# A change to a kernel

A Trainium2 kernel in raw Bass. Each change is traced through the code before it is run; then its result is given, and at the end why.

## The inputs

From the reference program:

~~~python
D_MODEL = 1024
BATCH = 1
SEQ = 1024
DEPTH = 1
N_META = 16
GLA_WIDTH = D_MODEL // 2
GLA_HEADS = 4
GLA_DV = GLA_WIDTH // GLA_HEADS
GLA_DK = GLA_DV // 2
GLA_QK = GLA_HEADS * GLA_DK
GATE_RANK = 16
GATE_NORM = 16.0
CHUNK = 64
SUB = 16
CONV_CH = D_MODEL - GLA_WIDTH
CONV_K = 3
D_FF = 4 * D_MODEL
EPS = 1e-6
PROJ_SIZES = (GLA_QK, GLA_QK, GLA_WIDTH, GLA_WIDTH, GATE_RANK, CONV_CH, CONV_CH, CONV_CH)
PROJ_WIDTH = 2 * GLA_QK + 2 * GLA_WIDTH + GATE_RANK + 3 * CONV_CH
_first_inputs = first_inputs
_narrow_inputs = first_inputs
HEAD_DIM = 64
W_FOX = (D_MODEL * 3 // 8) // HEAD_DIM * HEAD_DIM
N_HEADS_FOX = W_FOX // HEAD_DIM
CONV_CH_2 = D_MODEL // 4
W_DIL = D_MODEL - W_FOX - CONV_CH_2
N_HEADS_DIL = W_DIL // HEAD_DIM
DILATION_PAIRS = ((128, 1), (512, 4), (2048, 16))
CONV_K_2 = 31
FFN_CONV_K = 3
D_FF_2 = ((8 * D_MODEL // 3 + 127) // 128) * 128
Q_BLOCK = 128
OFF_QA = 0
OFF_KA = OFF_QA + W_FOX
OFF_VA = OFF_KA + W_FOX
OFF_FA = OFF_VA + W_FOX
def setup_inputs(seed=0):
    out = dict(first_inputs(seed))
    for name, value in second_inputs(seed + 1).items():
        if name != "x":
            out[name + "_2"] = value
    for name, value in third_inputs(seed + 2).items():
        if name != "x":
            out[name + "_3"] = value
    return out
def setup_inputs(seed=0):
    import zlib
    import numpy as np
    out = dict(_drawn_inputs(seed))
    spreads = {}
    factors = {'norm1_pre_3': 3.638, 'norm1_post_3': 3.91, 'b_pool_3': 3.636}
    for name, (base, spread) in spreads.items():
        noise = np.random.default_rng([zlib.crc32(name.encode()), seed]).standard_normal(out[name].shape)
        drawn = base * np.exp(spread * noise) if base else spread * noise
        out[name] = jnp.asarray(drawn.astype(out[name].dtype))
    for name, factor in factors.items():
        out[name] = (out[name] * factor).astype(out[name].dtype)
    return out
~~~

## The kernel

This version passes the check below. Parts that the changes do not touch are left out, as marked.

~~~python
from contextlib import ExitStack
import numpy as np
import concourse.bass as bass
from concourse import mybir
F = mybir.dt.float32
R = mybir.dt.float32r
BF = mybir.dt.bfloat16
U8 = mybir.dt.uint8
ALU = mybir.AluOpType
ACT = mybir.ActivationFunctionType
AX = mybir.AxisListType
MUL, ADD, SUB, MAX, MIN = ALU.mult, ALU.add, ALU.subtract, ALU.max, ALU.min
P = 128
S = 1024
NMETA = 16
# ... lines 16 to 26 stand in the diff
          or n >= 18 and (n - 18) % 12 in range(1, 7) or n == 61]
assert len(EARLY) + len(ROW_AT) == 44
# ... lines 29 to 33 left out
    at = 0
# ... lines 35 to 45 left out
        self.sem, self.step, self.n, self.at = sem, step, 0, {}
    def inc(self, *names):
        self.n += self.step
        for name in names:
            assert self.at.get(name, self.n) == self.n, name
            self.at[name] = self.n
        return self.sem, self.step
# ... lines 53 to 59 left out
    def wait_ge(self, sem, value):
        if value > self.passed.get(sem.name, 0):
            self.passed[sem.name] = value
            self.e.wait_ge(sem, value)
# ... lines 64 to 72 left out
def v3(ap, n):
    return ap.rearrange("p (a b) -> p a b", a=n)
def half(hf):
    return slice(512 * hf, 512 * hf + 512)
# ... lines 77 to 82 left out
    def mlp(up, dn, name_up, name_dn, sizes, pairs=False, aux=(), aux_at=()):
# ... lines 84 to 193 left out
def build(nc, d, out):
    ctx = ExitStack()
    with ctx:
# ... lines 197 to 199 left out
        XO, HO = base, base + 32768
        GO = HO + 65536
        WO = GO + 65536
        RO = WO + 24576
        TO = RO + 4096
        CO = TO + 12288
        def at(name, off, shape, dt=F):
            return nc.alloc_sbuf_tensor_at(name, list(shape), dt, offset=off)
# ... lines 208 to 216 left out
        X = at("X", XO, [P, 8, S])
        HH, HL = at("HH", HO, [P, 8, S], R), at("HL", HO + 32768, [P, 8, S], R)
        GH, GL = at("GH", GO, [P, 8, S], R), at("GL", GO + 32768, [P, 8, S], R)
        raw = [at(f"raw{i}", WO + 4096 * i, [P, 1024]) for i in range(4)]
        wlo = [at(f"wlo{i}", WO + 4096 * i, [P, 1024], R) for i in range(4)]
        whi = [at(f"whi{i}", WO + 16384 + 4096 * i, [P, 1024], R) for i in range(2)]
        RT = at("RT", RO, [P, S])
        T = [at(f"T{i}", TO + 4096 * i, [P, S]) for i in range(3)]
        ps = [ctx.enter_context(nc.psum_tensor(f"ps{i}", [P, 1024], F)) for i in range(3)]
        misc = ctx.enter_context(nc.psum_tensor("ps3", [P, 1024], F))
# ... lines 227 to 246 left out
        pbias, lz, gains = (at("pbias", meta_at, [P, 48]), at("lz", meta_at + 192, [P, 16]),
# ... lines 248 to 283 left out
        FM, SRD = at("FM", HO + 15 * 4096 + 3456, [P, 2, 4, 2]), at("SRD", HO + 15 * 4096 + 3520, [P, 8])
        SRF = at("SRF", HO + 15 * 4096 + 3552, [P, 8])
# ... lines 286 to 324 left out
        msc = nc.dram_tensor("msc", (S, 36), F, kind="Internal").ap()
        csc = nc.dram_tensor("csc", (6, S), F, kind="Internal").ap()
        wl = stream(d)
# ... lines 328 to 336 stand in the diff
        OL = {p: at(f"OL{p}", OAT[p] + 8192, [P, 4, 512], R) for p in OAT}
        OF = {p: at(f"OF{p}", OAT[p] + 8192, [P, 4, 512]) for p in OAT}
        AR = [T[1], RT, T[2]]
        TB = [HF[:, 2:4, half(1)], v3(T[1][:], 2), v3(T[2][:], 2), v3(T[0][:], 2)]
        hsc = nc.dram_tensor("hsc", (32, P, S), F, kind="Internal").ap()
# ... lines 342 to 353 stand in the diff
        def raw_of(name):
            n = int(np.prod(wl[widx[name]][1].shape[1:]))
            return raw[widx[name] % 4][:, 0:n]
        def pair_of(t, n):
            return (f"{t}{2 * n}", f"{t}{2 * n + 1}")
        def part(t, n, p):
            a, b = pair_of(t, n)
            if p in ("p5", "p6", "p3"):
                i = ("p5", "p6", "p3").index(p) + 3 * (n % 2)
                return (HXF[:, i, half(1)], HH[:, i, half(1)]) if i < 4 else (HF[:, i - 4, half(1)], HL[:, i - 4, half(1)])
# ... lines 364 to 381 stand in the diff
                return None
            return FIRST[g + 1] + j, j, g % 2
# ... lines 384 to 395 left out
        slot = {}
# ... lines 397 to 432 left out
        def at_of(name):
            return ac(name) if name in ac.at else dv(name)
        def either(name):
            return po(name) if name in po.at else dv(name)
# ... lines 437 to 455 left out
        def tensor(e):
# ... lines 457 to 482 left out
            def begin(name, hi, lo, toks, nk, k0=0, m=P, ks=None, between=None):
# ... lines 484 to 489 left out
                def step(n):
# ... lines 491 to 499 left out
                    for tok in toks(k0 + k):
                        q.wait_ge(*tok)
# ... lines 502 to 506 left out
                        i = e.matmul(o_[0:m, half(hf)], wlo_[k], hi[k0 + k][:, half(hf)], start=False, stop=last)
                    if last:
# ... lines 509 to 515 stand in the diff
                step = begin(name, hi, lo, toks, nk, **more)
                for n in range(nk):
                    step(n)
            def halves(names, hi, lo, toks, nk, k0=0, between=None, along=False):
                parts = []
                for hf in range(2):
                    order = [(n, k) for k in range(nk) for n in range(len(names))] if along else [(n, k) for n in range(len(names)) for k in range(nk)]
                    for n, k in order:
                        if n == len(parts):
                            parts.append((take(names[n]),) + weights(names[n], nk))
                            q.wait_ge(*po("lo " + names[n]))
                        o_, whi_, wlo_ = parts[n]
                        if between:
                            between(names[n], hf, k)
                        for tok in toks(k0 + k, hf):
                            q.wait_ge(*tok)
                        e.matmul(o_[:, half(hf)], whi_[k], hi[k0 + k][:, half(hf)], start=k == 0, stop=False)
                        e.matmul(o_[:, half(hf)], whi_[k], lo[k0 + k][:, half(hf)], start=False, stop=False)
                        i = e.matmul(o_[:, half(hf)], wlo_[k], hi[k0 + k][:, half(hf)], start=False, stop=k == nk - 1)
                        if k == nk - 1:
                            i.then_inc(*pe.inc(names[n] if hf else names[n] + " h0"))
            def fast(t, n):
                bx, bz, by, bw = corners(t, n)
                bank = {"p1": bx, "p2": bx, "p5": bz, "p3": bz, "p6": by, "p7": by, "p4": bw}
                for j, p in enumerate(PARTS):
                    q.wait_ge(*po(f"{t}lo {n} {p}"))
                    if p == "p2":
                        q.wait_ge(*ac(f"{t}s {n}"))
                    elif p == "p7":
# ... lines 545 to 555 stand in the diff
                        e.matmul(bank[p], wh[:, blk(k)], lo, start=False, stop=False, skip_group_check=True)
                        i = e.matmul(bank[p], wl_[:, blk(k)], hi, start=False, stop=k == 3, skip_group_check=True)
                    freed_ = {"p2": pair_of(t, n)[:1], "p7": pair_of(t, n)[1:]}.get(p, ())
                    i.then_inc(*pe.inc(f"{t}{n} {p}", *freed_))
# ... lines 560 to 566 stand in the diff
                job(f"{DN[t]}{g}_{j}", hhs if g % 2 else ghs, hls if g % 2 else gls, lambda k: [either(f"{DN[t]}l {FIRST[g] + k}")], SIZES[g])
            def sums_half(n, hf, at_, *tok):
                for t in tok:
                    q.wait_ge(*t)
                for b in range(4):
                    i = e.matmul(misc[:, at_ + b:at_ + b + 1], T[2][:, blk(4 * hf + b)], ones[:, 0:1], start=(b == 0), stop=True, skip_group_check=True)
                i.then_inc(*pe.inc(f"{n} ss{hf}"))
            def spread_half(n, hf, o_, *tok):
                for t in tok:
                    q.wait_ge(*t)
                for b in range(4 * hf, 4 * hf + 4):
                    i = e.transpose(o_[:, blk(b)], rms[:, 8 + b:9 + b].broadcast_to([P, P]), ident[:])
                i.then_inc(*pe.inc(f"{n} sp{hf}"))
# ... lines 580 to 639 left out
            hhs, hls = [HH[:, k, :] for k in range(8)], [HL[:, k, :] for k in range(8)]
            ghs, gls = [GH[:, k, :] for k in range(8)], [GL[:, k, :] for k in range(8)]
# ... lines 642 to 645 left out
            def h1(k):
# ... lines 647 to 923 left out
            def side(x):
# ... lines 925 to 948 left out
                else:
                    r_, tok = (SRD, dv("rd r")) if x[0] == "rd" else (SRF, dv(f"rf r{x[1]}"))
# ... lines 951 to 1003 left out
            for n, (what, g, j) in enumerate(mlp_plan("fup", "fdn", SIZES2)):
                if what == "up":
# ... lines 1006 to 1010 left out
                    job(f"fupb{m}", hhs, hls, lambda k: [dv(f"hl4 {k}")], 8,
                        between=None if m else lambda k: k == 5 and spread_misc("n4 sp", one, dv("n4 r1")))
# ... lines 1013 to 1071 left out
            def next_norm(name, hf, k):
                if (name, hf, k) == ("fa1_0", 0, 3):
                    sums_half("nm", 1, 512, dv("nm acc7 h1"), ac("nm sd h0"))
                elif (name, hf, k) == ("fa1_0", 0, 6):
# ... lines 1076 to 1095 stand in the diff
                for b in range(4):
                    i = e.matmul(misc[:, 512 + b:513 + b], t_[:, blk(4 + b)], ones[:, 0:1], start=(b == n_ == 0), stop=True, skip_group_check=True)
            i.then_inc(*pe.inc("nf ss1"))
            spread_half("nf", 1, misc, dv("nf r1 h1"))
        def scalar(e):
# ... lines 1101 to 1104 left out
            def highs(upto):
                while todo and widx[todo[0]] <= upto:
                    name = todo.pop(0)
                    q.wait_ge(*dma[f"w{widx[name] % 4}"](name))
# ... lines 1109 to 1116 stand in the diff
                        q.wait_ge(*pe(f"{t}15 p3"))
                    elif name in ("fdn0_6", "fupa6"):
                        q.wait_ge(*pe("fdn0_3" if name == "fdn0_6" else "fdn0_4"))
                    elif ridx[name] >= 2:
                        q.wait_ge(*pe(ring[ridx[name] - 2]))
                    e.activation(whi_of(name), v3(raw_of(name), 2) if name in SPLIT else raw_of(name), ACT.Copy).then_inc(*ac.inc("hi " + name))
            def behind(name):
                highs(widx[name] + 2)
            def square(n, k, x, *tok):
                for t in tok:
                    q.wait_ge(*t)
                if k == 0:
                    e.activation(T[2][:], x, ACT.Square).then_inc(*ac.inc(f"{n} sq0"))
                else:
                    if k > 2:
                        q.wait_ge(*either(f"{n} acc{k - 2}"))
                    e.activation(T[(k - 1) % 2][:], x, ACT.Square).then_inc(*ac.inc(f"{n} sq{k}"))
            def square_off(n, k, x):
                if k > 1:
                    q.wait_ge(*dv(f"{n} accb{k - 1}"))
                e.activation(ps[slot[n + " sq"]][:] if k else T[2][:], x, ACT.Square).then_inc(*ac.inc(f"{n} sq{k}"))
            def root(n, width, double=False):
                q.wait_ge(*pe(n + (" ssb" if double else " ss")))
                e.activation(rms[:, 0:8], misc[:, 512:520], ACT.Sqrt, scale=1.0 / width, bias=epsc[:]).then_inc(*ac.inc(n + " sd"))
                if double:
                    q.wait_ge(*dv(n + " s2"))
                    e.activation(rms[:, 16:24], rms[:, 16:24], ACT.Sqrt, scale=1.0 / width, bias=epsc[:]).then_inc(*ac.inc(n + " sd2"))
# ... lines 1144 to 1148 left out
            def meta_rows(name):
# ... lines 1150 to 1154 left out
                e.activation(x, misc[0:2 * NMETA, 0:x.shape[1]], ACT.Copy).then_inc(*ac.inc(name + " mt"))
            def meta_out(name, dst, *tok):
# ... lines 1157 to 1159 left out
                e.activation(dst, misc[0:dst.shape[0], 512:512 + dst.shape[1]], ACT.Copy).then_inc(*ac.inc(name + " meta"))
            def logsig(n, zs, bias, o_abs, *tok):
# ... lines 1162 to 1165 left out
                e.activation(o_abs, o_abs, ACT.Exp, scale=-1.0).then_inc(*ac.inc(n + " exp"))
# ... lines 1167 to 1171 left out
            def high(n, x, dst, *tok, scale=1.0):
                for t in tok:
                    q.wait_ge(*t)
                e.activation(dst, x, ACT.Copy, scale=scale).then_inc(*ac.inc(n))
            def operands1(t, g):
                for i in range(4):
                    high(f"{t}o5f {i}", OF["p5"][:, i, :], OF["p5"][:, i, :], dv(f"{t}o5d {i}"), scale=g(i))
                for i in range(4):
                    q.wait_ge(*ac(f"{t}o5f {i}"))
                    high(f"{t}o5h {i}", OF["p5"][:, i, :], OH["p5"][:, i, :])
            def operands2(t, i):
# ... lines 1183 to 1189 stand in the diff
                elif p == "p4":
                    q.wait_ge(*dma[f"w{widx[b] % 4}"](b))
# ... lines 1192 to 1209 stand in the diff
                    e.activation(x, x, ACT.Relu, bias=bias(f)).then_inc(*ac.inc(f"{t}r{f}"))
                    q.wait_ge(*ac.now())
                e.activation(x, x, ACT.Square).then_inc(*ac.inc(f"{t}sq {f}"))
            def high_down(t, f, k, up):
# ... lines 1214 to 1230 stand in the diff
                        elif (n, j) == (15, 4):
                            for k in range(8):
                                q.wait_ge(*pe(f"{t}15 p4" if k < 4 else f"{t}15 p7"))
                                high_down(t, k, k, 0)
                highs(following(t, 0))
                fast_square(t, 15, 1, bias)
                fast_square(t, 15, 0, bias)
# ... lines 1238 to 1243 stand in the diff
                    high_down(t, *next_tile(n)[:2], 1 - next_tile(n)[2])
            highs(0)
            q.wait_ge(*dv("tm"))
            e.activation(HM[:, :, 0, :], TM[:], ACT.Copy).then_inc(*ac.inc("hmh"))
            q.wait_ge(*dma["meta"]("meta"))
            highs(1)
            for n in range(2):
                e.activation(SQM[:, :, n, :], XM[:], ACT.Square).then_inc(*ac.inc("sqm" if n else "sqm0"))
            q.wait_ge(*pe("meta ss"))
            e.activation(st[0:2 * NMETA, 0:1], misc[0:2 * NMETA, 0:1], ACT.Sqrt, scale=1.0 / 1024, bias=epsc[0:2 * NMETA, :]).then_inc(*ac.inc("meta sd"))
# ... lines 1254 to 1638 left out
            def mixed(m, hf=None):
# ... lines 1640 to 1642 left out
                q.wait_ge(*pe(f"wo3{m} h0" if hf == 0 else f"wo3{m}"))
# ... lines 1644 to 1646 left out
                e.activation(t[:, h], o_, ACT.Square).then_inc(*ac.inc(f"nm sq{m}{tag}"))
                e.activation(MIX[:, m, h], o_, ACT.Copy, scale=gains[:, 8 + m:9 + m]).then_inc(*ac.inc(f"mix{m}{tag}", *([] if hf == 0 else [f"free wo3{m}"])))
            def root_half(n, hf, at_):
                q.wait_ge(*pe(f"{n} ss{hf}"))
                e.activation(rms[:, 4 * hf:4 * hf + 4], misc[:, at_:at_ + 4], ACT.Sqrt, scale=1.0 / 1024, bias=epsc[:]).then_inc(*ac.inc(f"{n} sd h{hf}"))
# ... lines 1652 to 1665 left out
            for hf in range(2):
                h = half(hf)
                for k in range(8):
                    high(f"hh6 {k} {hf}", X[:, k, h], HH[:, k, h], either(f"x6 {k} {hf}"), pe("wo37"), scale=gains[:, 16 + k:17 + k])
                    if (k, hf) == (1, 0):
                        mixed(7, 1)
                        highs(widx["fa1_2"])
                    elif (k, hf) == (5, 0):
                        root_half("nm", 1, 512)
                    elif (k, hf) == (7, 1):
                        root_half("nx", 0, 0)
                    t = T[(k - 1) % 2] if k else T[2]
                    if k == 0:
                        q.wait_ge(*pe(f"nm ss{hf}"))
                    elif k > 2:
                        q.wait_ge(*either(f"nx acc{k - 2} h{hf}"))
# ... lines 1682 to 1705 stand in the diff
                down("fa1_", n)
                if g == 0:
                    q.wait_ge(*pe(f"fa2_0_{j}"))
                    q.wait_ge(*dma[f"x{j}"]("spill2"))
                    q.wait_ge(*dv("nx acc7 h1"))
                    e.activation(X[:, j, :], ps[slot[f"fa2_0_{j}"]][:], ACT.Copy).then_inc(*ac.inc(f"fa2_ x0 {j}", f"free fa2_0_{j}"))
                elif g == 4 and 0 < j < 6:
                    on_last7(j - 1)
            for hf in range(2):
                h = half(hf)
                for m in (5, 6, 7):
                    q.wait_ge(*dv(f"fa2_ x4 {m} h{hf}"))
                    q.wait_ge(*dv(f"nf acc{m - 2}" if m < 7 else f"nf acc5 h{hf}"))
                    e.activation(T[(m - 1) % 2][:, h], X[:, m, h], ACT.Square).then_inc(*ac.inc(f"nf sq{m} h{hf}"))
                    e.activation(X[:, m, h], X[:, m, h], ACT.Copy, scale=gains[:, 24 + m:25 + m]).then_inc(*ac.inc(f"xg {m} h{hf}"))
                root_half("nf", hf, 512)
        def vector(e):
            q = Waits(e)
            def tt(o, a, b, op, *names):
                e.tensor_tensor(o, a, b, op).then_inc(*dv.inc(*names))
            def stt(o, a, s_, b, op0, op1, *names):
                e.scalar_tensor_tensor(out=o, in0=a, scalar=s_, in1=b, op0=op0, op1=op1).then_inc(*dv.inc(*names))
            def copy(o, a, *names):
                e.tensor_copy(o, a).then_inc(*dv.inc(*names))
            def by_rt(g, dst, *names):
                q.wait_ge(*pe(g))
                e.tensor_tensor(dst, ps[slot[g]][:], RT[:], MUL).then_inc(*dv.inc("free " + g, *names))
            def low(n, x, g, hi, dst):
                q.wait_ge(*ac(n.replace("hl", "hh")))
                e.scalar_tensor_tensor(out=dst, in0=x, scalar=g, in1=hi.bitcast(F), op0=MUL, op1=SUB).then_inc(*dv.inc(n))
# ... lines 1736 to 1751 left out
            def factors(n, double=False):
                s1, r1, s2_, r2, r12 = (rms[:, 8 * i:8 * i + 8] for i in range(5))
# ... lines 1754 to 1935 left out
            def operands1(t):
                for i in range(4):
                    tt(OF["p5"][:, i, :], X[:, i, half(1)], X[:, i, half(0)], SUB, f"{t}o5d {i}")
            def operands2(t, i, g):
                x = X[:, i + 4, :]
                q.wait_ge(*ac(f"{t}o5f {i}"))
                stt(OF["p6"][:, i, :], x[:, half(1)], g(i + 4), OF["p5"][:, i, :], MUL, SUB, f"{t}o6f {i}")
# ... lines 1943 to 1965 stand in the diff
                tt(b1, b1, a1, SUB, f"{t}s7 {n}")
                q.wait_ge(*dv(f"{t}s5 {n}"))
                tt(s2, s1, a1, SUB, f"{t}s6 {n}")
                q.wait_ge(*dv.now())
                tt(s3, a2, s2, SUB, f"{t}s3 {n}")
            def finish(o, x, hf, bias, *names):
                if bias:
                    tt(o, x, RT[:, half(hf)], MUL, *names)
                else:
# ... lines 1975 to 1985 stand in the diff
                    q.wait_ge(*dv.now())
                    tt(hb[:, 1, :], hb[:, 0, :], bz, ADD, f"{t}c22a {n}")
# ... lines 1988 to 1995 left out
                elif p == "p3":
                    tt(ha[:, 1, :], ha[:, 1, :], bz, ADD, f"{t}c12a {n}", *([f"free {t} xz"] if n == 15 else []))
                    q.wait_ge(*dv.now())
                    finish(ha[:, 1, :], ha[:, 1, :], 1, bias, f"{t}c12 {n}")
            def low_down(t, k):
# ... lines 2001 to 2007 stand in the diff
                    fast_step(t, n, "p7", bias)
                    if n == 15:
                        low_down(t, 1)
# ... lines 2011 to 2020 stand in the diff
                if m:
# ... lines 2022 to 2047 left out
                return col("norm_mlp", k)
            q.wait_ge(*pe("wo7"))
# ... lines 2050 to 2058 stand in the diff
                    fast_sums("up", 2)
                drain("up", f, False)
# ... lines 2061 to 2461 left out
            def fc_gain(k):
                return gains[:, 16 + k:17 + k]
            for k in range(8):
# ... lines 2465 to 2482 stand in the diff
                q.wait_ge(*(dv(f"fa2_ x{g - 1} {j}") if g > 1 else first_copy_x(j)))
                if n < 37:
# ... lines 2485 to 2487 left out
            def last_x(m, hf):
                h = half(hf)
                name = f"fa2_4_{m}"
                q.wait_ge(*pe(name if hf else name + " h0"))
                q.wait_ge(*dv(f"fa2_ x3 {m}"))
                tt(X[:, m, h], ps[slot[name]][:, h], X[:, m, h], ADD, f"fa2_ x4 {m} h{hf}")
            def outputs(hf, *ks):
                h = half(hf)
                q.wait_ge(*pe(f"nf sp{hf}"))
# ... lines 2497 to 2523 left out
        def gpsimd(e):
# ... lines 2525 to 2528 left out
            def lows(upto):
                while todo and widx[todo[0]] <= upto:
                    name = todo.pop(0)
                    q.wait_ge(*ac("hi " + name))
                    if name in SPLIT:
                        e.tensor_tensor(v3(wlo_of(name), 2), v3(raw_of(name), 2), whi_of(name).bitcast(F), SUB).then_inc(*po.inc("lo " + name))
                        continue
                    e.tensor_tensor(wlo_of(name), raw_of(name), whi_of(name).bitcast(F), SUB).then_inc(*po.inc("lo " + name))
            def behind(name):
                lows(widx[name] + 2)
            def tt(o, a, b, op, *names):
                e.tensor_tensor(o, a, b, op).then_inc(*po.inc(*names))
# ... lines 2541 to 2545 left out
            def low(n, x, hi, dst, tok):
                q.wait_ge(*tok)
                tt(dst, x, hi.bitcast(F), SUB, n)
# ... lines 2549 to 2559 left out
            e.memset(v3(T[2][:], 8)[:, :, 0:1], 0.0).then_inc(*po.inc("keep"))
# ... lines 2561 to 2580 left out
            def row_tile(name, vec, *tok):
                w_ = raw_of(name).rearrange("p (k m) -> p k m", k=8)
                q.wait_ge(*dma[f"w{widx[name] % 4}"](name))
# ... lines 2584 to 2595 stand in the diff
                    q.wait_ge(*dv(f"{t}s6 {n}"))
                elif p in ("p2", "p6"):
# ... lines 2598 to 2605 stand in the diff
                    low(f"{DN[t]}l {k}", GF[:, k, :], GH[:, k, :], GL[:, k, :], ac(f"{DN[t]}h {k}"))
# ... lines 2607 to 2622 stand in the diff
                down("up", n)
            behind("gg0")
# ... lines 2625 to 2718 left out
            for n in (1, 3, 5, 7):
                q.wait_ge(*dv(f"mixn {n} 0"))
                tt(X[:, n, half(0)], X[:, n, half(0)], MIX[:, n, half(0)], ADD, f"x6 {n} 0")
                if n == 1:
                    lows(widx["fa1_2"])
# ... lines 2724 to 2732 stand in the diff
            for hf in range(2):
# ... lines 2734 to 2738 left out
        def sync(e):
# ... lines 2740 to 2816 left out
            def spill(t, f, x, *tok):
                for k in tok:
                    q.wait_ge(*k)
                load(f"h{f % 4}", v3(hsc[f], 2), x, f"{t}h {f}")
            def reload(t, f, k, up, *tok):
                for x in tok:
                    q.wait_ge(*x)
# ... lines 2824 to 2849 stand in the diff
                if f in (0, 2):
                    q.wait_ge(*dma["h1" if f == 0 else "h2"]("uph 29" if f == 0 else "uph 30"))
# ... lines 2852 to 2855 left out
            for n in range(40):
                if n > 32:
                    q.wait_ge(*dv(f"dn x4 {n - 33}"))
# ... lines 2859 to 2863 left out
            q.wait_ge(*dv("dn x4 7"))
# ... lines 2865 to 2943 left out
        (pe, ac, dv, po), dma = counts(Draft)
# ... lines 2945 to 2947 left out
        (pe, ac, dv, po), dma = counts(Count)
# ... lines 2949 to 3073 left out
~~~

## The check

Each version is built for the chip and then run in the instruction-level simulator with its race detector on. The run must end, and the outputs must be finite and agree with the reference within bounds. A version can fail by a data race, a semaphore race, a deadlock, NaN or inf, wrong values, a read of memory that it has not written, or a refusal by the build. The simulator fills memory that was never written with NaN and refuses most reads of bytes that still belong to an earlier tile.

## Change 1, to the kernel above

~~~diff
--- before.py
+++ after.py
@@ -16,11 +16,13 @@
 EPS = 1e-6
 FF2 = 2816
 NPAIR = FF2 // 128
-ADAS = [[2 * n, 2 * n + 1] if n < 24 else [] for n in range(40)]
+ADAS = [[2 * n, 2 * n + 1] if n < 8 else [n + 8] if n < 24 else [2 * n - 16, 2 * n - 15] if n < 32 else [] for n in range(40)]
+assert sum(ADAS, []) == list(range(48))
 PARTS = ("p1", "p5", "p6", "p4", "p7", "p2", "p3")
 DN = {"up": "dn", "fa1_": "fa2_"}
-SIZES, FIRST = [8, 8, 8, 4, 4], [0, 8, 16, 24, 28]
-FAST = {f"{t}{f}" for t in DN for f in range(4, 32)}
+SIZES, FIRST = [8, 4, 4, 8, 8], [0, 8, 12, 16, 24]
+ORD = {"up": 2, "fa1_": 3}
+FAST = {f"{t}{f}" for t in DN for f in range(2 * ORD[t], 32)}
 SPLIT = ("dn0_0", "fa2_0_0")
 EARLY = ("qa1", "qa2", "ka0", "ka1")
 ROW_AT = [n for n in range(2, 62) if n < 5 or 14 <= n < 53 and (n - 14) % 12 < 3
@@ -328,9 +330,10 @@
         widx = {name: i for i, (name, ap, sp_) in enumerate(wl)}
         cut = [name for name, ap, sp_ in wl if sp_ and name not in FAST]
         cidx = {name: i for i, name in enumerate(cut)}
-        ring = [name for name in cut if name != "fa1_1" and name not in SPLIT]
+        ring = [name for name in cut if name not in ("fa1_1", "fa1_3", "fa2_4_7") and name not in SPLIT]
         ridx = {name: i for i, name in enumerate(ring)}
         WX = at("WX", RO, [P, 1024], R)
+        WY = at("WY", GO + 16384, [P, 1024], R)
         HXF, HF, GF = unit("HXF", HO, 0, [P, 8, S]), unit("HF", HO, 8, [P, 8, S]), unit("GF", GO, 8, [P, 8, S])
         OAT = {"p4": GO, "p7": GO + 16384, "p5": GO + 32768, "p6": GO + 49152}
         OH = {p: at(f"OH{p}", OAT[p], [P, 4, 512], R) for p in OAT}
@@ -342,12 +345,12 @@
         def whi_of(name):
             n = int(np.prod(wl[widx[name]][1].shape[1:]))
             if name == "fa2_4_7":
-                return whi[ridx[name] % 2][:, n:2 * n]
+                return HL[:, 0, :]
             if name == "fdn0_6":
                 return whi[ridx["fdn0_5"] % 2][:, n:2 * n]
             if name in SPLIT:
                 return HH[:, 0:2, half(1)]
-            return (WX if name == "fa1_1" else whi[ridx[name] % 2])[:, 0:n]
+            return (WX if name == "fa1_1" else WY if name == "fa1_3" else whi[ridx[name] % 2])[:, 0:n]
         def wlo_of(name):
             n = int(np.prod(wl[widx[name]][1].shape[1:]))
             return wlo[widx[name] % 4][:, 0:n]
@@ -364,18 +367,29 @@
             name, h = {"p1": (a, 0), "p2": (a, 1), "p7": (b, 0), "p4": (b, 1)}[p]
             return raw_of(name)[:, half(h)], wlo_of(name)[:, half(h)]
         def wh_of(t, w):
-            return at_whi[(ridx[f"{t}2"] + w % 4 // 2) % 2][w % 2]
+            return at_whi[(ridx[WAS[t][0]] + w % 4 // 2) % 2][w % 2]
         at_whi = [[whi[i][:, half(h)] for h in range(2)] for i in range(2)]
         def operand(p, k):
             if p in OAT:
                 return OH[p][:, k, :], OL[p][:, k, :]
             k, h = {"p1": (k, 0), "p2": (k + 4, 0), "p3": (k + 4, 1)}[p]
             return HH[:, k, half(h)], HL[:, k, half(h)]
+        WAS = {t: [f"{t}{f}" for f in range(2 * ORD[t]) if f"{t}{f}" in ridx][-2:] for t in DN}
         def corners(t, n):
             xz, yw = ps[slot[t + " xz"]], ps[slot[t + " yw"]]
             return xz[:, half(0)], xz[:, half(1)], yw[:, half(0)], yw[:, half(1)]
-        def hidden(n):
-            return TB[2 * (n % 2)], TB[2 * (n % 2) + 1]
+        def hidden(t, n):
+            i = (n - ORD[t]) % 2
+            return TB[2 * i], TB[2 * i + 1]
+        def earlier(t, n, hf):
+            m = ORD[t]
+            if n > m + 1:
+                return 2 * n - 4 + hf
+            return None if (n, hf) == (m, 0) else max(f for f in range(2 * m) if f % 3 == {(m, 1): 1, (m + 1, 0): 2, (m + 1, 1): 0}[n, hf])
+        def last_tx(t):
+            return dma["h0" if ORD[t] == 2 else "h2"](f"{t}h 28" if ORD[t] == 2 else f"{t}h 30")
+        def spilled(t, f):
+            return dma[f"h{f % 4}"](f"{t}h {f}")
         def next_tile(n):
             g, j = divmod(n, 8)
             if g == 4 or j >= SIZES[g + 1]:
@@ -509,7 +523,7 @@
                         i.then_inc(*pe.inc(name))
                     elif (name, n) == ("zu3", 3):
                         i.then_inc(*pe.inc("zu3 late"))
-                    elif n == 3 and name in ("up3", "fa1_3"):
+                    elif n == 3 and name in [pair_of(t, ORD[t] - 1)[1] for t in DN]:
                         i.then_inc(*pe.inc(name + " half"))
                 return step
             def job(name, hi, lo, toks, nk, **more):
@@ -545,11 +559,11 @@
                         q.wait_ge(*dv(f"{t}u2 {n}"))
                     elif p == "p3":
                         q.wait_ge(*dv(f"{t}c22a {n}"))
-                    elif n > 2:
+                    elif n > ORD[t]:
                         q.wait_ge(*dv({"p1": f"{t}c11 {n - 1}", "p5": f"{t}c12a {n - 1}", "p6": f"{t}u3 {n - 1}", "p4": f"{t}c21a {n - 1}"}[p]))
-                    wh, wl_ = wh_of(t, 7 * (n - 2) + j), part(t, n, p)[1]
+                    wh, wl_ = wh_of(t, 7 * (n - ORD[t]) + j), part(t, n, p)[1]
                     for k in range(4):
-                        if n == 2 and p in OAT:
+                        if n == ORD[t] and p in OAT:
                             q.wait_ge(*either(f"{t}o{p[1]}l {k}"))
                         hi, lo = operand(p, k)
                         e.matmul(bank[p], wh[:, blk(k)], hi, start=k == 0 and p not in ("p2", "p7", "p3"), stop=False, skip_group_check=True)
@@ -560,7 +574,7 @@
             def fast_all(t):
                 take(t + " xz")
                 take(t + " yw")
-                for n in range(2, 16):
+                for n in range(ORD[t], 16):
                     fast(t, n)
             def down(t, n):
                 g, j = divmod(n, 8)
@@ -1076,20 +1090,22 @@
                     spread_half("nm", 1, misc, dv("nm r1 h1"))
                 elif (name, hf, k) == ("fa1_0", 1, 4):
                     sums_half("nx", 0, 0, dv("nx acc7 h0"), dv("mixn 7 0"))
+                elif (name, hf, k) == ("fa1_1", 1, 7):
+                    sums_half("nx", 1, 512, dv("nx acc7 h1"), dv("mixn 7 1"))
             halves(["fa1_0", "fa1_1", "fa1_2"], hhs, hls, lambda k, hf: [dv(f"hl6 {k} {hf}")], 8, between=next_norm, along=True)
-            sums_half("nx", 1, 512, dv("nx acc7 h1"), dv("mixn 7 1"))
             spread_half("nx", 0, misc, dv("nx r1 h0"))
-            spread_half("nx", 1, misc, dv("nx r1 h1"))
             def tail(name, hf, k):
                 if (name, hf, k) == ("fa2_4_6", 1, 0):
                     sums_half("nf", 0, 512, dv("nf acc7 h0"))
-                elif (name, hf, k) == ("fa2_4_6", 1, 1):
+                elif (name, hf, k) == ("fa2_4_6", 1, 2):
                     spread_half("nf", 0, misc, dv("nf r1 h0"))
-            job("fa1_3", hhs, hls, lambda k: [], 8)
+            job("fa1_3", hhs, hls, lambda k: [], 8, between=lambda k: k == 2 and spread_half("nx", 1, misc, dv("nx r1 h1")))
+            for f in range(4, 2 * ORD["fa1_"]):
+                job(f"fa1_{f}", hhs, hls, lambda k: [], 8)
             fast_all("fa1_")
             for n in range(37):
                 down("fa1_", n)
-            halves(["fa2_4_5", "fa2_4_6", "fa2_4_7"], ghs, gls, lambda k, hf: [either(f"fa2_l {FIRST[4] + k}")], 4, between=tail)
+            halves(["fa2_4_5", "fa2_4_6", "fa2_4_7"], ghs, gls, lambda k, hf: [either(f"fa2_l {FIRST[4] + k}")], 8, between=tail)
             q.wait_ge(*ac("nf sd h0"))
             for n_, (t_, tok) in enumerate(((T[2], dv("nf acc5 h1")), (T[1], ac("nf sq6 h1")), (T[0], ac("nf sq7 h1")))):
                 q.wait_ge(*tok)
@@ -1109,8 +1125,10 @@
                     t = "up" if name[:2] == "dn" else "fa1_"
                     if name == "fa1_1":
                         q.wait_ge(*dv("zu3"))
+                    elif name == "fa1_3":
+                        q.wait_ge(*pe("sp3"))
                     elif name == "fa2_4_7":
-                        q.wait_ge(*pe("fa2_4_3"))
+                        q.wait_ge(*pe("fa2_3_7"))
                     elif name in SPLIT:
                         q.wait_ge(*pe(f"{t}14 p6"))
                     elif name in ("dn0_1", "dn0_2", "fa2_0_1", "fa2_0_2"):
@@ -1183,7 +1201,7 @@
                 for p in ("p6", "p4", "p7"):
                     high(f"{t}o{p[1]}h {i}", OF[p][:, i, :], OH[p][:, i, :], dv(f"{t}o{p[1]}f {i}"))
             def fast_hi(t, w):
-                n, p = w // 7 + 2, PARTS[w % 7]
+                n, p = w // 7 + ORD[t], PARTS[w % 7]
                 a, b = pair_of(t, n)
                 if p in ("p1", "p2"):
                     q.wait_ge(*dma[f"w{widx[a] % 4}"](a))
@@ -1192,18 +1210,16 @@
                 else:
                     q.wait_ge(*dv(f"{t}s{p[1]} {n}"))
                 if w > 3:
-                    q.wait_ge(*pe(f"{t}{(w - 4) // 7 + 2} {PARTS[(w - 4) % 7]}"))
+                    q.wait_ge(*pe(f"{t}{(w - 4) // 7 + ORD[t]} {PARTS[(w - 4) % 7]}"))
                 else:
-                    q.wait_ge(*pe(f"{t}2" if w < 2 else f"{t}3"))
+                    q.wait_ge(*pe(WAS[t][w // 2]))
                 e.activation(wh_of(t, w), part(t, n, p)[0], ACT.Copy).then_inc(*ac.inc(f"{t}hi {n} {p}"))
-            def spilled(t, f):
-                return dma[f"h{f % 4}"](f"{t}h {f}")
             def fast_s(t, n):
                 q.wait_ge(*pe(f"{t}{n} p1"))
-                q.wait_ge(*spilled(t, 2 * n - 3))
-                e.activation(hidden(n)[1][:, 1, :], corners(t, n)[0], ACT.Copy).then_inc(*ac.inc(f"{t}s {n}"))
+                q.wait_ge(*spilled(t, earlier(t, n, 1)))
+                e.activation(hidden(t, n)[1][:, 1, :], corners(t, n)[0], ACT.Copy).then_inc(*ac.inc(f"{t}s {n}"))
             def fast_square(t, n, hf, bias):
-                x, f = hidden(n)[hf], 2 * n + hf
+                x, f = hidden(t, n)[hf], 2 * n + hf
                 q.wait_ge(*dv(f"{t}c21 {n}" if hf else f"{t}c12 {n}"))
                 q.wait_ge(*dv(f"{t}c22 {n}" if hf else f"{t}c11 {n}"))
                 if bias:
@@ -1214,17 +1230,18 @@
                 x, o = (HF, HH) if up else (GF, GH)
                 high(f"{DN[t]}h {f}", x[:, k, :], o[:, k, :], dma[f"hr{k if up else 8 + k}"](f"{t}hr {f}"))
             def fast_all(t, bias=None):
-                for w in range(4):
+                for w in range(2 if bias else 0, 4):
                     fast_hi(t, w)
-                for n in range(2, 16):
+                m = ORD[t]
+                for n in range(m, 16):
                     for j in range(7):
-                        if 0 < 7 * (n - 2) + j < 95:
-                            fast_hi(t, 7 * (n - 2) + j + 3)
-                        if n > 2 and j == 0:
+                        if 0 < 7 * (n - m) + j < 7 * (16 - m) - 3:
+                            fast_hi(t, 7 * (n - m) + j + 3)
+                        if n > m and j == 0:
                             fast_square(t, n - 1, 1, bias)
                         elif j == 1:
                             fast_s(t, n)
-                            if n > 2:
+                            if n > m:
                                 fast_square(t, n - 1, 0, bias)
                         if (n, j) == (15, 1):
                             highs(following(t, -1))
@@ -1238,6 +1255,8 @@
             def down(t, n):
                 if n < 39:
                     highs(following(t, n))
+                elif t == "up":
+                    highs(widx["gg0"])
                 if next_tile(n):
                     if n == 0:
                         q.wait_ge(*pe(f"{DN[t]}0_0"))
@@ -1682,24 +1701,49 @@
                     else:
                         q.wait_ge(*dv(f"nm acc7 h{hf}"))
                     e.activation(t[:, h], X[:, k, h], ACT.Square).then_inc(*ac.inc(f"nx sq{k} h{hf}"))
-            operands1("fa1_", lambda i: gains[:, 16 + i:17 + i])
+            q.wait_ge(*pe("fa1_0"))
+            q.wait_ge(*dv("nx acc7 h1"))
+            e.activation(T[0][:], ps[slot["fa1_0"]][:], ACT.Copy).then_inc(*ac.inc("fa1_c0", "free fa1_0"))
+            root_half("nx", 1, 512)
             for i in range(4):
-                operands2("fa1_", i)
-            highs(widx["fa1_3"])
-            root_half("nx", 1, 512)
+                high(f"fa1_o5f {i}", OF["p5"][:, i, :], OF["p5"][:, i, :], dv(f"fa1_o5d {i}"), scale=gains[:, 16 + i:17 + i])
             for hf in range(2):
                 q.wait_ge(*pe(f"nx sp{hf}"))
+                if hf == 0:
+                    q.wait_ge(*pe("fa1_1"))
                 e.activation(RT[:, half(hf)], misc[:, half(hf)], ACT.Copy).then_inc(*ac.inc("nx rt" if hf else "nx rt0"))
             def on_last7(m):
-                square("nf", m, X[:, m, :], dv(f"fa2_ x4 {m}"), *([spilled("fa1_", f) for f in (29, 30, 31)] if m == 0 else []))
+                square("nf", m, X[:, m, :], dv(f"fa2_ x4 {m}"), *([spilled("fa1_", f) for f in (28, 29, 30, 31)] if m == 0 else []))
                 e.activation(X[:, m, :], X[:, m, :], ACT.Copy, scale=gains[:, 24 + m:25 + m]).then_inc(*ac.inc(f"xg {m}"))
             def relu(f):
                 q.wait_ge(*dv(f"fa1_t{f}"))
                 e.activation(T[f % 3][:], T[f % 3][:], ACT.Relu, bias=bias7(f)).then_inc(*ac.inc(f"fa1_r{f}"))
             def bias7(f):
                 return pbias[:, 12 + f:13 + f]
-            for f in range(4):
+            def fa1_square(f):
+                q.wait_ge(*ac(f"fa1_r{f}"))
+                e.activation(T[f % 3][:], T[f % 3][:], ACT.Square).then_inc(*ac.inc(f"fa1_s{f}"))
+            for f in range(3):
                 relu(f)
+                fa1_square(f)
+                high(f"fa1_o5h {f}", OF["p5"][:, f, :], OH["p5"][:, f, :])
+            high("fa1_o5h 3", OF["p5"][:, 3, :], OH["p5"][:, 3, :])
+            highs(widx["fa1_4"])
+            for i in range(4):
+                high(f"fa1_o6h {i}", OF["p6"][:, i, :], OH["p6"][:, i, :], dv(f"fa1_o6f {i}"))
+            relu(3)
+            fa1_square(3)
+            highs(widx["fa1_5"])
+            for i in range(4):
+                high(f"fa1_o4h {i}", OF["p4"][:, i, :], OH["p4"][:, i, :], dv(f"fa1_o4f {i}"))
+            relu(4)
+            fa1_square(4)
+            for w in range(2):
+                fast_hi("fa1_", w)
+            for i in range(4):
+                high(f"fa1_o7h {i}", OF["p7"][:, i, :], OH["p7"][:, i, :], dv(f"fa1_o7f {i}"))
+            relu(5)
+            fa1_square(5)
             fast_all("fa1_", bias7)
             for n in range(40):
                 g, j = divmod(n, 8)
@@ -1943,23 +1987,30 @@
                 q.wait_ge(*dv.now())
                 stt(OF["p4"][:, i, :], x[:, half(0)], g(i + 4), OF["p6"][:, i, :], MUL, SUB, f"{t}o4f {i}")
                 stt(OF["p7"][:, i, :], X[:, i, half(0)], g(i), OF["p6"][:, i, :], MUL, SUB, f"{t}o7f {i}")
+            def operand_lows(t, i):
+                for p, tok in (("p5", f"{t}o6f {i}"), ("p6", f"{t}o7f {i}"), ("p4", f"{t}o4f {i}"), ("p7", f"{t}o7f {i}")):
+                    q.wait_ge(*dv(tok))
+                    q.wait_ge(*ac(f"{t}o{p[1]}h {i}"))
+                    tt(OL[p][:, i, :], OF[p][:, i, :], OH[p][:, i, :].bitcast(F), SUB, f"{t}o{p[1]}l {i}")
             def drain(t, f, bias):
                 x = T[f % 3]
                 q.wait_ge(*pe(f"{t}{f}"))
                 if f > 2:
-                    q.wait_ge(*dma[f"h{f - 3}"](f"{t}h {f - 3}"))
-                if bias:
+                    q.wait_ge(*spilled(t, f - 3))
+                if bias and f == 0:
+                    q.wait_ge(*ac("fa1_c0"))
+                    tt(x[:], x[:], RT[:], MUL, "fa1_t0")
+                elif bias:
                     tt(x[:], ps[slot[f"{t}{f}"]][:], RT[:], MUL, f"{t}t{f}", f"free {t}{f}")
-                    q.wait_ge(*ac(f"{t}r{f}"))
                 else:
                     stt(x[:], ps[slot[f"{t}{f}"]][:], 0.0, RT[:], MAX, MUL, f"{t}t{f}", f"free {t}{f}")
                     q.wait_ge(*dv.now())
-                tt(x[:], x[:], x[:], MUL, f"{t}s{f}")
+                    tt(x[:], x[:], x[:], MUL, f"{t}s{f}")
             def fast_sums(t, n):
                 a, b = pair_of(t, n)
                 q.wait_ge(*dma[f"w{widx[a] % 4}"](a))
                 q.wait_ge(*dma[f"w{widx[b] % 4}"](b))
-                q.wait_ge(*pe(f"{t}{n - 2} p3" if n > 3 else f"{t}3 half"))
+                q.wait_ge(*pe(f"{t}{n - 2} p3" if n > ORD[t] + 1 else pair_of(t, ORD[t] - 1)[1] + " half"))
                 a1, a2, b1, b2 = raw_of(a)[:, half(0)], raw_of(a)[:, half(1)], raw_of(b)[:, half(0)], raw_of(b)[:, half(1)]
                 s1, s2, s3 = (part(t, n, p)[0] for p in ("p5", "p6", "p3"))
                 tt(s1, b1, b2, ADD, f"{t}s5 {n}")
@@ -1975,11 +2026,12 @@
                     stt(o, x, 0.0, RT[:, half(hf)], MAX, MUL, *names)
             def fast_step(t, n, p, bias):
                 bx, bz, by, bw = corners(t, n)
-                ha, hb = hidden(n)
+                ha, hb = hidden(t, n)
                 q.wait_ge(*pe(f"{t}{n} {p}"))
                 if p == "p6":
                     q.wait_ge(*ac(f"{t}s {n}"))
-                    q.wait_ge(*dma[f"h{2 * (n % 2)}"](f"{t}h {2 * n - 4}"))
+                    if n > ORD[t]:
+                        q.wait_ge(*spilled(t, earlier(t, n, 0)))
                     tt(ha[:, 1, :], hb[:, 1, :], by, ADD, f"{t}u2 {n}")
                 elif p == "p7":
                     tt(hb[:, 0, :], hb[:, 1, :], by, ADD, f"{t}u3 {n}")
@@ -2001,7 +2053,7 @@
                 q.wait_ge(*ac(f"{DN[t]}h {k}"))
                 tt(GL[:, k, :], GF[:, k, :], GH[:, k, :].bitcast(F), SUB, f"{DN[t]}l {k}")
             def fast_all(t, bias=False):
-                for n in range(2, 16):
+                for n in range(ORD[t], 16):
                     if n < 15:
                         fast_sums(t, n + 1)
                     fast_step(t, n, "p6", bias)
@@ -2011,10 +2063,10 @@
                     fast_step(t, n, "p2", bias)
                     if n == 15:
                         low_down(t, 3)
+                        low_down(t, 5)
+                        low_down(t, 7)
                     fast_step(t, n, "p4", bias)
                     fast_step(t, n, "p3", bias)
-                low_down(t, 5)
-                low_down(t, 7)
             for m in range(8):
                 q.wait_ge(*dma[f"x{m}"]("load2"))
                 to_x(f"wo{m}", m, f"x2 {m}")
@@ -2050,9 +2102,13 @@
             operands1("up")
             operands2("up", 0, mlp_gain)
             operands2("up", 1, mlp_gain)
+            operand_lows("up", 0)
             factors("n2")
             operands2("up", 2, mlp_gain)
+            operand_lows("up", 1)
             operands2("up", 3, mlp_gain)
+            operand_lows("up", 2)
+            operand_lows("up", 3)
             q.wait_ge(*ac("n2 rt"))
             for f in range(4):
                 if f == 3:
@@ -2465,18 +2521,43 @@
                 q.wait_ge(*at_x6(k))
             q.wait_ge(*pe("wo37"))
             operands1("fa1_")
-            for i in range(4):
-                operands2("fa1_", i, fc_gain)
             factors_half("nx", 1)
             def on_last7(m):
                 square_sum("nf", m)
             def first_copy_x(j):
                 return ac(f"fa2_ x0 {j}")
+            def fresh(p, i):
+                if p == "p6":
+                    q.wait_ge(*ac(f"fa1_o5f {i}"))
+                    stt(OF["p6"][:, i, :], X[:, i + 4, half(1)], fc_gain(i + 4), OF["p5"][:, i, :], MUL, SUB, f"fa1_o6f {i}")
+                    return
+                q.wait_ge(*dv(f"fa1_o6f {i}"))
+                x, g = (X[:, i + 4, half(0)], fc_gain(i + 4)) if p == "p4" else (X[:, i, half(0)], fc_gain(i))
+                stt(OF[p][:, i, :], x, g, OF["p6"][:, i, :], MUL, SUB, f"fa1_o{p[1]}f {i}")
+            def fresh_low(p, i):
+                q.wait_ge(*dv({"p5": f"fa1_o6f {i}", "p6": f"fa1_o7f {i}", "p4": f"fa1_o4f {i}", "p7": f"fa1_o7f {i}"}[p]))
+                q.wait_ge(*ac(f"fa1_o{p[1]}h {i}"))
+                tt(OL[p][:, i, :], OF[p][:, i, :], OH[p][:, i, :].bitcast(F), SUB, f"fa1_o{p[1]}l {i}")
+            for i in range(4):
+                fresh("p6", i)
             q.wait_ge(*ac("nx rt"))
-            for f in range(4):
-                if f == 3:
-                    fast_sums("fa1_", 2)
+            for f in range(3):
                 drain("fa1_", f, True)
+            for i in range(4):
+                fresh_low("p5", i)
+            for i in range(4):
+                fresh("p4", i)
+            drain("fa1_", 3, True)
+            for i in range(4):
+                fresh("p7", i)
+                fresh_low("p6", i)
+            drain("fa1_", 4, True)
+            for i in range(4):
+                fresh_low("p4", i)
+            fast_sums("fa1_", 3)
+            drain("fa1_", 5, True)
+            for i in range(4):
+                fresh_low("p7", i)
             fast_all("fa1_", True)
             for n in range(8, 40):
                 g, j = divmod(n, 8)
@@ -2584,12 +2665,8 @@
                 for t in tok:
                     q.wait_ge(*t)
                 tt(w_, w_, vec.unsqueeze(2).broadcast_to([P, 8, P]), MUL, name)
-            def operand_lows(t, i):
-                for p, tok in (("p5", f"{t}o6f {i}"), ("p6", f"{t}o7f {i}"), ("p4", f"{t}o4f {i}"), ("p7", f"{t}o7f {i}")):
-                    q.wait_ge(*dv(tok))
-                    low(f"{t}o{p[1]}l {i}", OF[p][:, i, :], OH[p][:, i, :], OL[p][:, i, :], ac(f"{t}o{p[1]}h {i}"))
             def fast_lo(t, w):
-                n, p = w // 7 + 2, PARTS[w % 7]
+                n, p = w // 7 + ORD[t], PARTS[w % 7]
                 x, o = part(t, n, p)
                 q.wait_ge(*ac(f"{t}hi {n} {p}"))
                 if p in ("p1", "p4", "p5"):
@@ -2598,8 +2675,9 @@
                     q.wait_ge(*dv(f"{t}s3 {n}"))
                 e.tensor_tensor(o, x, wh_of(t, w).bitcast(F), SUB).then_inc(*po.inc(f"{t}lo {n} {p}"))
             def fast_all(t):
-                for w in range(98):
-                    if w == 95:
+                m = 7 * (16 - ORD[t])
+                for w in range(m):
+                    if w == m - 3:
                         lows(following(t, -1))
                     fast_lo(t, w)
                 for k in (0, 2, 4, 6):
@@ -2607,16 +2685,13 @@
             def down(t, n):
                 if n < 39:
                     lows(following(t, n))
+                elif t == "up":
+                    lows(widx["gg0"])
                 if next_tile(n):
                     f, k, to_g = next_tile(n)
                     x, h, o = (GF, GH, GL) if to_g else (HF, HH, HL)
                     low(f"{DN[t]}l {f}", x[:, k, :], h[:, k, :], o[:, k, :], ac(f"{DN[t]}h {f}"))
             lows(widx["up1"])
-            operand_lows("up", 0)
-            operand_lows("up", 1)
-            lows(widx["up2"])
-            operand_lows("up", 2)
-            operand_lows("up", 3)
             lows(widx["up3"])
             fast_all("up")
             for n in range(40):
@@ -2724,9 +2799,7 @@
             for n in (1, 3, 5, 7):
                 q.wait_ge(*dv(f"mixn {n} 1"))
                 tt(X[:, n, half(1)], X[:, n, half(1)], MIX[:, n, half(1)], ADD, f"x6 {n} 1")
-            for i in range(4):
-                operand_lows("fa1_", i)
-            lows(widx["fa1_3"])
+            lows(widx[pair_of("fa1_", ORD["fa1_"] - 1)[1]])
             fast_all("fa1_")
             for n in range(40):
                 down("fa1_", n)
@@ -2824,26 +2897,27 @@
                 q.wait_ge(*dma[f"h{f % 4}"](f"{t}h {f}"))
                 load(f"hr{k if up else 8 + k}", (HF if up else GF)[:, k, :], hsc[f], f"{t}hr {f}")
             def fast_all(t):
-                for f in range(4):
+                m = 2 * ORD[t]
+                for f in range(m):
                     behind(f"{t}{f}")
                     if f:
-                        spill(t, f - 1, v3(T[f - 1][:], 2), dv(f"{t}s{f - 1}"))
-                spill(t, 3, v3(T[0][:], 2), dv(f"{t}s3"))
-                for n in range(2, 16):
+                        spill(t, f - 1, v3(T[(f - 1) % 3][:], 2), at_of(f"{t}s{f - 1}"))
+                spill(t, m - 1, v3(T[(m - 1) % 3][:], 2), at_of(f"{t}s{m - 1}"))
+                for n in range(ORD[t], 16):
                     loads(widx[f"{t}0"] + 2 * n + 4)
                     loads(widx[f"{t}0"] + 2 * n + 5)
-                    spill(t, 2 * n + 1, hidden(n)[1], ac(f"{t}sq {2 * n + 1}"))
+                    spill(t, 2 * n + 1, hidden(t, n)[1], ac(f"{t}sq {2 * n + 1}"))
                     if n == 14:
                         for k in range(4):
                             reload(t, k, k, 0, pe(f"{t}15 p5"))
-                    spill(t, 2 * n, hidden(n)[0], ac(f"{t}sq {2 * n}"))
+                    spill(t, 2 * n, hidden(t, n)[0], ac(f"{t}sq {2 * n}"))
                     if n == 14:
                         for k in range(4, 8):
                             reload(t, k, k, 0, pe(f"{t}15 p6"))
             def down(t, n):
                 if next_tile(n):
                     f, k, to_g = next_tile(n)
-                    reload(t, f, k, 1 - to_g, pe(f"{t}15 p3"), dma["h0"](f"{t}h 28"), *([pe(f"{DN[t]}{n // 8 - 1}_7")] if n > 7 else []))
+                    reload(t, f, k, 1 - to_g, pe(f"{t}15 p3"), last_tx(t), *([pe(f"{DN[t]}{n // 8 - 1}_7")] if n > 7 else []))
                 behind("{}{}_{}".format(DN[t], *divmod(n, 8)))
             def row_load(f):
                 q.wait_ge(*dv("red ada%d" % (f - 3) if f > 2 else "upc12 15"))
~~~

### Trace

1. Diff, in order.
 - ADAS redistributes 48 row ids, with an assert. SIZES/FIRST become [8,4,4,8,8] and [0,8,12,16,24]. ORD sets the ordinary pairs: 2 for `up`, 3 for `fa1_`. FAST follows ORD.
 - `ring` drops `fa1_3` and `fa2_4_7`. `WY` is a new [P,1024] R buffer at GO+16384. `whi_of` sends `fa1_3` to WY and `fa2_4_7` to `HL[:, 0, :]`.
 - `WAS`, `hidden(t, n)`, `earlier`, `last_tx` and `spilled` generalise indices of slots, T buffers and h0..h3.
 - Tensor: `nx` sums half 1 moves into the halves, spread half 1 moves into job `fa1_3` at k == 2, jobs `fa1_4` and `fa1_5` are added, and the last halves take 8 tiles.
 - Scalar: waits for `fa1_3` and `fa2_4_7`; squares for `fa1_` move here; operands, RT copies and highs are rearranged.
 - Vector: operand lows move here from gpsimd; `drain`, `fast_sums` and `low_down` are altered; new `fresh` and `fresh_low`.
 - Gpsimd and sync: loop bounds, lows and spills follow ORD.

2. ADAS. n = 0..7 gives 0..15, n = 8..23 gives 16..31, n = 24..31 gives 32..47. The assert holds. The sizes sum to 32, and FIRST is their prefix sum.

3. Down groups. `next_tile(0)` is (8, 0, 0), filling HF/HH/HL for group 1. n = 8..11 fills G tiles for group 2. n = 16..23 fills eight H tiles 16..23, and n = 24..31 fills G tiles 24..31. Job parity matches: `hhs if g % 2 else ghs`. The final halves use `ghs`, `FIRST[4] + k`, nk = 8, so k reaches tile 31. These agree.

4. `fa2_4_7` in `HL[:, 0, :]`. Could group 3 still be reading HL tile 0? The high is preceded by `q.wait_ge(*pe("fa2_3_7"))`, the last job of group 3, and group 4 reads only G tiles. The row holds 1024 columns, enough for eight 128-column blocks. That wait closes it.

5. T buffers for `fa1_`, m = 3. Ordinary f = 0..5 use T0,T1,T2,T0,T1,T2. `hidden(3)` is (TB[0], T1), `hidden(4)` is (T2, T0). `earlier(3,1)` is the largest f below 6 with f % 3 == 1, which is 4, the last holder of T1. `earlier(4,0)` is 5 (T2) and `earlier(4,1)` is 3 (T0). From n = 5, `2 * n - 4 + hf` gives 6 and 7, the spills of tile 3 in the same buffers. For m = 2 the values are 1, 2 and 3. All point to the actual former holder. `earlier(3,0)` is None, and `fast_step` guards that with `if n > ORD[t]`.

6. WY overlap. WY covers GO+16384..20479, which are rows 0 and 1 of `OH["p7"]`. `fa1_o7h 0` overwrites it; is job `fa1_3` finished? `relu(4)` stands before it and waits `dv("fa1_t4")`, and drain 4 waits `pe("fa1_4")`. The Trainium skill (tensor engine page) states that matmuls start and complete in program order, so `fa1_3` is finished. What occupied GO+16384 earlier is in left-out lines, guarded here only by `pe("sp3")`; not judged.

7. Squares and spills. `fa1_square` on scalar waits `ac(fa1_r f)`, and the spill takes `at_of(f"{t}s{f - 1}")`, which finds the name in ac for `fa1_` and in dv for `up`. For `up`, `tt(... MUL, f"{t}s{f}")` remains inside the else branch. Drain 0 of `fa1_` reads T[0], filled by `fa1_c0`, after waiting `ac("fa1_c0")`. Names resolve.

8. The `nx` statistics chain. Tensor order: the halves, with `sums_half("nx", 1, 512, ...)` at (`fa1_1`, 1, 7); then `spread_half("nx", 0, ...)`; then job `fa1_3` with `between=lambda k: k == 2 and spread_half("nx", 1, misc, dv("nx r1 h1"))`. So `nx sp1` is incremented only after tensor has passed k = 0 and k = 1 of `fa1_3`. Those matmuls use `whi_of("fa1_3")` = WY, written by the scalar activation that increments `hi fa1_3`, and `wlo`, written by gpsimd after `q.wait_ge(*ac("hi " + name))`. In the old text both spreads preceded job `fa1_3`, so they did not depend on its weights.

9. Question: does scalar issue `hi fa1_3` before it waits on `nx sp1`? Scalar order in the printed lines: the two-half loop, whose only call is `highs(widx["fa1_2"])` at (1, 0); `pe("fa1_0")` and `fa1_c0`; `root_half("nx", 1, 512)`; four `fa1_o5f`; then the RT loop, where hf = 1 does `q.wait_ge(*pe("nx sp1"))`. Only later, after relu, square and `o5h` for f = 0..2 and `o5h 3`, comes `highs(widx["fa1_4"])`. The removed block held `highs(widx["fa1_3"])`, and no call up to that index replaces it before the RT loop.

10. Could an earlier call have taken `fa1_3`? `highs` pops while `widx[todo[0]] <= upto`. The call with `fa1_2` stops below `fa1_3` if names run in index order. Sync's `loads(widx[f"{t}0"] + 2 * n + 4)` treats `fa1_f` as index `fa1_0` + f, so `widx["fa1_3"]` is one above `widx["fa1_2"]`. The numbered lines from `for hf in range(2)` through the RT loop are all printed, so no unseen call sits between. The construction of `todo` and the lines before the loop are left out; a call there reaching `fa1_3` would make both the printed `fa1_2` call and the former `fa1_3` call idle. Nothing printed suggests that.

11. The cycle. Scalar is blocked at `pe("nx sp1")`, with `hi fa1_3` behind it in its own stream. Gpsimd is blocked at `ac("hi fa1_3")` before `lo fa1_3`. Tensor is blocked at the start of `fa1_3` for those weights, with spread half 1 behind at k = 2. The `begin` body is partly left out, but `halves` shows the pattern `weights(...)` plus `po("lo " + ...)`, and the third matmul of a step reads `wlo_[k]`, so step 0 cannot run without them. Vector is not at fault: `factors_half("nx", 1)` needs only `nx sd h1` from `root_half`, which scalar has already issued. Vector then stops at `ac("nx rt")`. The wait is closed on every schedule.

12. Remaining places. `fast_hi` for `fa1_` issues w = 0, 1 early, and `fast_all` starts at 2 with bias, so no index is repeated. Its last index, w = 90, is reached at 7*12+3+3, and the bound `7 * 13 - 3` = 88 admits 87. In `up` the bound is 95, as before. `low_down(t, 5)` and `low_down(t, 7)` run before the last p4/p3 steps; they wait on `ac(h k)`, which scalar issues at (15, 4) after `pe p7` and spilled reloads, without needing p3.

13. Weighing. Index arithmetic, T reuse and the HL and WY overlaps close on quoted waits. The one finding is steps 8 to 11: moving spread half 1 into job `fa1_3` while its high falls after the wait for that spread. It needs no particular timing. The forecast is that the run stops with scalar, gpsimd and tensor waiting on one another, before any value could be compared.

Verdict before the run: it deadlocks (chance of passing: 12 in 100).

### Result

The version deadlocked.

~~~text
DeadlockException: Deadlock detected!
simulate(): machine quiescent with 55 timeline(s) still parked — deadlock:
  core 0 I-1114: parked on SemWait { wait: SyncWait { sync_type: semaphore, id: 101, ant_name: Some("act_done"), wait_mode: sem_ge_imm, wait_value: Some(1109), wait_reg: None }, receive_overhead_ns: 0 }
  core 0 I-23655: parked on SemWait { wait: SyncWait { sync_type: semaphore, id: 103, ant_name: Some("pool_done"), wait_mode: sem_ge_imm, wait_value: Some(502), wait_reg: None }, receive_overhead_ns: 29 }
~~~

## Trying a fix

Steps 8 to 11 found it. Of the two printed waits, `act_done` 1109 and `pool_done` 502, the second is likely that for `lo fa1_3`; the other parked timelines are not shown. Scalar must issue that high before waiting for `nx sp1`; after `fa1_o5f` the WY bytes are settled too.

~~~diff
--- before.py
+++ after.py
@@ -1708,4 +1708,5 @@
             for i in range(4):
                 high(f"fa1_o5f {i}", OF["p5"][:, i, :], OF["p5"][:, i, :], dv(f"fa1_o5d {i}"), scale=gains[:, 16 + i:17 + i])
+            highs(widx["fa1_3"])
             for hf in range(2):
                 q.wait_ge(*pe(f"nx sp{hf}"))
~~~

The high of `fa1_3` then needs only its load, `sp3` and earlier vector work, so gpsimd and tensor can reach k == 2 and the spread. Waiting for `fa1_o5d 3` first also puts the WY write after every `x6` sum and `wo37`. The load was already needed before the RT wait in the passing kernel. The remaining risk is a second fault behind this one, in the reordered lows, the rearranged down groups or the left-out lines. Chance of passing: 76 in 100.

The patched version passed the check.

The pass confirms that the one added call cures the deadlock; the patched version was not run on a chip. The forecast's "needs only its load, `sp3` and earlier vector work" is too narrow: in scalar's order the high also stands behind `pe("fa1_0")` and `root_half("nx", 1, 512)`. That every `x6` sum and `wo37` precede the WY write already follows from scalar's printed `hh6` loop, which waits for them before `fa1_o5f`.

## Why change 1 failed

Each engine issues its waits in program order, so a wait can pass only if nothing that its increment needs is queued behind it on the same engine. That rule comes from the code's per-engine streams. Before the change both spreads preceded job `fa1_3`, and scalar called `highs(widx["fa1_3"])` ahead of the RT loop; either alone kept the cycle open.

A chip would hang too: the Trainium skill (Debugging Trainium Hangs) lists an unsatisfiable set of semaphore waits as a usual cause.

The trace in hindsight. The trace's forecast was right, and by the real cause; steps 8 to 11 decided it.

Step 7 is false in "remains inside the else branch": before the change that `tt` stood after the if/else and served both cases; the change moved it into the else branch. The conclusion on names is unaffected. Step 1 is loose in listing `low_down` as altered: its body is unchanged, and only the calls for 5 and 7 moved.

Step 10 leaned on the unseen filling of `todo`, on lines before the loop and on `mixed`, which the loop calls and whose body is partly left out, so its "no unseen call" was not shown. The runs settle it: had an earlier call taken `fa1_3`, the call added in the patched version would have been idle and the deadlock would have stayed. Step 11 leaned on the partly left-out `begin`.

To carry over. When a producer is moved inside a job that needs its own weights, check in each engine's program order that the weights' preparation is issued before any wait on that producer. Check also where each removed preparation call is now made.
